# A change to a kernel

A Trainium2 kernel in raw Bass. Each change is traced through the code before it is run; then its result is given, and at the end why.

## The inputs

From the reference program:

~~~python
D_MODEL = 1024
BATCH = 1
SEQ = 512
DEPTH = 2
DEC_BATCH = 8
DEC_SEQ = 1
PAST_LEN = 4096
PAGE_SIZE = 128
N_BRANCH = 4
BR_WIDTH = D_MODEL // N_BRANCH
HEAD_DIM = 64
N_HEADS = BR_WIDTH // HEAD_DIM
RW_H = N_HEADS
RET_H = N_HEADS
GDN_H = N_HEADS
HG_H = N_HEADS
RW_LORA_W = D_MODEL // 16
RW_LORA_A = D_MODEL // 16
RW_LORA_G = D_MODEL // 8
RW_COLS = 3 * BR_WIDTH + RW_LORA_W + RW_LORA_A + RW_LORA_G
RW_GN_EPS = 64e-5
RET_COLS = 4 * BR_WIDTH
ROPE_BASE = 10000.0
GDN_CONV = 4
GDN_CONV_CH = 3 * BR_WIDTH
GDN_COLS = 4 * BR_WIDTH + 2 * GDN_H
HG_COLS = 4 * BR_WIDTH
GATE_COLS = N_BRANCH * D_MODEL
OFF_RET = RW_COLS
OFF_GDN = OFF_RET + RET_COLS
OFF_HG = OFF_GDN + GDN_COLS
OFF_GATE = OFF_HG + HG_COLS
IN_COLS = OFF_GATE + GATE_COLS
D_FF = ((8 * D_MODEL + 3 * 256 - 1) // (3 * 256)) * 256
CHUNK = 64
NORM_EPS = 1e-6
kernel_name = 'hybrid_rwkv7_retnet_gdn_hgrn2_step'
~~~

The reference program's inputs, by name, type and shape:

~~~text
x_prompt: float32 [1, 512, 1024]
x_sample: float32 [8, 1, 1024]
c_prompt: float32 [1, 1024]
c_sample: float32 [8, 1024]
state_rwkv: float32 [2, 8, 4, 64, 64]
state_rwkv_shift: float32 [2, 8, 1, 1024]
state_ret: float32 [2, 8, 4, 64, 64]
state_gdn: float32 [2, 8, 4, 64, 64]
state_gdn_conv: float32 [2, 8, 3, 768]
state_hgrn: float32 [2, 8, 4, 64, 64]
ada_w: float32 [2, 1024, 6144]
ada_b: float32 [2, 6144]
norm_mix_w: float32 [2, 1024]
w_in: float32 [2, 1024, 8200]
rw_mu: float32 [2, 1024]
rw_w0: float32 [2, 256]
rw_w2: float32 [2, 64, 256]
rw_a0: float32 [2, 256]
rw_a2: float32 [2, 64, 256]
rw_g2: float32 [2, 128, 256]
rw_k_k: float32 [2, 256]
rw_k_a: float32 [2, 256]
rw_r_k: float32 [2, 4, 64]
rw_ln_w: float32 [2, 256]
rw_ln_b: float32 [2, 256]
gdn_conv_w: float32 [2, 4, 768]
gdn_a_log: float32 [2, 4]
gdn_dt_bias: float32 [2, 4]
gdn_norm_w: float32 [2, 64]
hg_lb_logits: float32 [2, 256]
hg_norm_w: float32 [2, 256]
w_branch: float32 [2, 4, 256, 1024]
w_out: float32 [2, 1024, 1024]
norm_ffn_w: float32 [2, 1024]
w_gate_up: float32 [2, 1024, 5632]
w_down: float32 [2, 2816, 1024]
final_norm_w: float32 [1024]
~~~

## The kernel

This version passes the check below. Parts that the changes do not touch are left out, as marked.

~~~python
from contextlib import ExitStack
import numpy as np
import concourse.bass as bass
from concourse import mybir
F32 = mybir.dt.float32
F32R = mybir.dt.float32r
U8 = mybir.dt.uint8
ALU = mybir.AluOpType
ACT = mybir.ActivationFunctionType
AX_X = mybir.AxisListType.X
P128 = 128
D = 1024
KT = D // P128
SEQ, DEC = 512, 8
TT = SEQ + DEC
HALF = TT // 2
DEPTH = 2
HD = 64
CH = 128
BLK = 32
# ... lines 21 to 30 left out
HG, RW, GD, RT = range(4)
# ... lines 32 to 44 left out
CONSTS, NCONST = columns(
    ("ident", 128), ("ones", 128), ("blocks", 128), ("rot", 128), ("row0", 128), ("row64", 128), ("incl", 128),
# ... lines 47 to 50 left out
N_ADA = 6 * KT
N_ADA_FIRST = 2 * KT
ADA_STEP = 4
ADA_TILES = ADA_STEP // 2
N_COND = ADA_STEP * P128
# ... lines 56 to 61 stand in the diff
          GD: [10, 10, 8, 8, 4] + [5] * DIAGONAL,
          RT: [8, 4, 8]}
PAIR = {HG: [4] * 6, RW: [3, 3, 3, 3, 4, 4],
# ... lines 65 to 69 left out
def plan_layer():
    def gates(n):
        return [("gate", n, m) for m in range(KT)]
    def project(n):
        return [("proj", n, m) for m in range(8)] + ([("beta", n, 0)] if n == GD else [])
    def with_modulation(n, tasks):
        m = N_ADA_FIRST + ADA_STEP * sum(PARTS_BESIDE[x] for x in range(n))
        first = len(tasks) - 2 * PARTS_BESIDE[n]
        out = tasks[:first]
        for i in range(first, len(tasks), 2):
            out += [("ada", n, m), tasks[i], ("ada", n, m + ADA_TILES), tasks[i + 1], ("turn", n, m)]
# ... lines 81 to 86 left out
    for n in (HG, RW, GD, RT):
        tasks, stages, given, idle = beside[n], STAGES[n], 0, 0
        for i in range(stages):
# ... lines 90 to 94 left out
            if n == RW and i in EARLY_AFTER:
                assert ("beta", GD, 0) in tasks[:given]
                plan.append(("mix", EARLY, EARLY_AFTER[i]))
    return plan + gates(RT)
def first_modulation():
    out = []
    for m in range(0, N_ADA_FIRST, ADA_TILES):
        out.append(("ada", m))
        if m and m % ADA_STEP == 0:
            out.append(("turn", m - ADA_STEP))
    return out + [("turn", N_ADA_FIRST - ADA_STEP)]
def wall_tiles():
    tiles = [("ada", m) for m in range(N_ADA_FIRST)]
    for kind, n, m in plan_layer():
        if kind == "ada":
            tiles += [("ada", m + j) for j in range(ADA_TILES)]
        if kind in ("proj", "gate"):
# ... lines 112 to 117 left out
def beside_inner(layer):
    if layer == DEPTH - 1:
        return {f: [] for f in range(-1, FT + 1)}
    out = {f: [] for f in range(-1, FT + 1)}
    out[-1] = [("ada", 0), ("ada", 2)]
    out[0] = [("turn", 0)]
    for f, m in ((3, 4), (9, 8)):
        out[f], out[f + 2], out[f + 3] = [("ada", m)], [("ada", m + ADA_TILES)], [("turn", m)]
    out[FT] = [("ada", 12), ("ada", 14), ("turn", 12)]
    return out
def wall_uses(layer):
    tiles = wall_tiles()
    coming = {f: [("ada", m + j) for kind, m in x if kind == "ada" for j in range(ADA_TILES)]
              for f, x in beside_inner(layer).items()}
# ... lines 132 to 135 left out
def loads(uses):
    order = list(range(len(uses)))
    for i in range(ADA_TILES, len(uses)):
        if uses[i][0] != "ada" and uses[i - 1][0] == "ada":
            at = order.index(i)
            order[at - ADA_TILES:at + 1] = [i] + order[at - ADA_TILES:at]
    slot, turn, previous = {}, {}, {}
    held, times = [None] * RING, [0] * RING
    for i in order:
        r = min(range(RING), key=lambda r: -1 if held[r] is None else held[r])
        assert held[r] is None or held[r] < i and all(x is not None for x in held)
# ... lines 147 to 149 left out
        turn[i] = times[r]
    return order, slot, turn, previous
class Count:
    def __init__(self):
        self.n = {}
    def next(self, sem):
        self.n[sem.num] = self.n.get(sem.num, 0) + 1
        return self.n[sem.num]
def build(nc, xt, wall, wbranch, wsmall, params, lora, cond, consts, masks, rope, rettab, logits, fnorm, shift,
# ... lines 159 to 161 left out
    with ctx:
        def sb(name, shape, dt=F32):
            return ctx.enter_context(nc.sbuf_tensor(name, shape, dt))
# ... lines 165 to 218 left out
        S = sb("S", [P128, 2, P128])
# ... lines 220 to 237 left out
        mx = ctx.enter_context(nc.psum_tensor("mx", [P128, 4, 512], F32))
        gm = ctx.enter_context(nc.psum_tensor("gm", [P128, 2, 2, 512], F32))
# ... lines 240 to 245 left out
        H_parts, MG_parts, AF_parts = ({"hi": a, "lo": b} for a, b in ((H_hi, H_lo), (MG_hi, MG_lo), (AF_hi, AF_lo)))
# ... lines 247 to 250 left out
        def cst(name):
            a, n = CONSTS[name]
            return CN[:, a:a + n]
# ... lines 254 to 291 left out
        i64b = cst("i64").unsqueeze(1).to_broadcast([P128, 16, HD])
# ... lines 293 to 295 left out
        for name in ["weights_used", "wb_loaded0", "wb_loaded1", "gemm_done", "evac0", "evac1", "gate_used", "gate_ready",
                     "mix_done_v", "mix_done_a", "operands_v", "operands_a", "for_scalar", "for_vector",
# ... lines 298 to 304 left out
        gemm_done, evac = s["gemm_done"], [s["evac0"], s["evac1"]]
        gate_used, gate_ready = s["gate_used"], s["gate_ready"]
        mix_done_v, mix_done_a = s["mix_done_v"], s["mix_done_a"]
        operands_v, operands_a = s["operands_v"], s["operands_a"]
# ... lines 309 to 325 left out
        LG = WK[:, 0, 0, 0:2 * DEPTH].rearrange("p (l t) -> p l t", l=DEPTH)
        LE = WK[:, 0, 0, 16:16 + 2 * DEPTH].rearrange("p (l t) -> p l t", l=DEPTH)
# ... lines 328 to 331 left out
        first = first_modulation()
        first_use, product, shared = [], 0, 0
        for kind, _ in first:
            product += 1
            if kind == "ada":
                shared += 1
                first_use += [(weights_used, shared), (gemm_done, product)]
        sums_after = first.index(("ada", N_ADA_FIRST - 2 * ADA_TILES))
        with nc.Block() as blk:
            @blk.sync
            def _(sp):
                for dst, src in ((CI, cond), (CN[:, :], consts)):
                    sp.dma_start(dst, src).then_inc(cond_loaded, 16)
                for i in range(N_ADA_FIRST):
# ... lines 346 to 352 left out
                        sp.wait_ge(*first_use[i - RING])
                    sp.dma_start(ring[:, i % RING], wall[0, TILE["ada", i]]).then_inc(ring_full[i % RING], 16)
            @blk.tensor
# ... lines 356 to 361 stand in the diff
                    if g >= 2:
                        pe.wait_ge(evac[g % 2], g // 2)
                    out = gm[:, g % 2]
                    if kind == "ada":
                        for i in range(ADA_TILES):
                            pe.wait_ge(ring_full[used % RING], 16 * (used // RING + 1))
                            w = ring[:, used % RING].rearrange("p (j a) m -> p j (a m)", j=2)
                            used += 1
# ... lines 370 to 375 left out
                    else:
                        last = first.index(("ada", m + ADA_TILES))
# ... lines 378 to 384 left out
                    if x == sums_after:
                        pe.wait_ge(squares_ready, 1)
                        for hf in range(2):
                            ins = pe.matmul(mx[:, hf, 0:HALF], cst("ones"), H[:, 0, HALF * hf:HALF * (hf + 1)],
# ... lines 389 to 391 left out
            def _(dve):
# ... lines 393 to 400 left out
                dve.tensor_reduce(PICK[:, :], cst("ident").rearrange("p (c n) -> p n c", c=4), AX_X, ALU.add
# ... lines 402 to 405 left out
                for l in range(1, DEPTH):
                    step(dve.tensor_tensor(top, top, LG[:, l, :], ALU.max))
                for l in range(DEPTH):
# ... lines 409 to 411 left out
                for l in range(1, DEPTH):
# ... lines 413 to 415 left out
                step(dve.tensor_reduce(WK[:, 3, 0, 0:8].rearrange("p (h q) -> p q h", h=2),
                                       cst("ident").rearrange("p (q h x) -> p q h x", h=2, x=SBLK), AX_X, ALU.add))
                step(dve.tensor_reduce(HALVES[:, :], WK[:, 3, 0, 0:8].rearrange("p (h q) -> p h q", h=2), AX_X, ALU.add))
                for l in range(1, DEPTH):
# ... lines 420 to 427 left out
                for kind, m in first:
                    product += 1
                    if kind == "turn":
                        dve.wait_ge(gemm_done, product)
                        dve.transpose(MT9[:, :], gm[:, (product - 1) % 2, 0, 0:P128]).then_inc(evac[(product - 1) % 2], 1)
# ... lines 433 to 437 left out
                    if (kind, m) == ("turn", 0):
# ... lines 439 to 448 left out
            def _(act):
# ... lines 450 to 452 left out
                for x, (kind, m) in enumerate(first):
# ... lines 454 to 458 left out
                    if (kind, m) == ("ada", 0):
                        act.wait_ge(init_step, 2 * DEPTH + 2)
# ... lines 461 to 472 left out
        for layer in range(DEPTH):
# ... lines 474 to 535 left out
            on_scalar = {j for j, (i, _) in enumerate(splits)
# ... lines 537 to 539 left out
            for x, (kind, n, m) in enumerate(plan):
                products += 2 if kind == "gate" else kind != "mix"
                if kind == "gate" and n in (RW, GD):
# ... lines 543 to 549 left out
            def _(sp):
# ... lines 551 to 553 left out
                def load_tile(i):
                    while i in LOADS[loaded[0]:]:
                        x = LOADS[loaded[0]]
                        loaded[0] += 1
                        if PREVIOUS[x] is not None:
                            sp.wait_ge(*last_use[PREVIOUS[x]])
                        tile = TILE[uses[x]]
                        sp.dma_start(ring[:, SLOT[x]], wall[layer + 1, tile] if tile < N_ADA_FIRST else wall_l[tile]
                                     ).then_inc(ring_full[SLOT[x]], 16)
                i, b = 0, 0
                for kind, n, m in plan:
                    if kind == "proj" and (n, m) == (HG, 2):
                        sp.dma_start(wsm[:, :, :], of_layer(wsmall).rearrange("l p k n -> (l p) k n")
                                     ).then_inc(small_loaded, 16)
                    if kind == "proj" and (n, m) == (HG, 4):
                        sp.dma_start(xsave, X[:, :, :]).then_inc(x_saved, 16)
                    if kind == "ada":
                        for _ in range(ADA_TILES):
                            load_tile(i)
                            i += 1
                    if kind in ("proj", "gate"):
                        load_tile(i)
                        i += 1
                    if kind == "gate" and m % 2:
# ... lines 578 to 581 left out
                while i < len(uses):
                    if uses[i] == ("gu", 2 * RING) and layer + 1 < DEPTH:
                        sp.wait_ge(gemm_done, first_inner)
                        for dst, src in ((PR[:, :], params[layer + 1]), (LO[:, :, :], lora[layer + 1]),
                                         (SHI[:, :, :], shift[layer + 1]), (CVI[:, :, :, :], convst[layer + 1])):
# ... lines 587 to 590 left out
            def _(pool):
                zero = cst("zero").unsqueeze(2).to_broadcast([P128, 8, P128])
# ... lines 593 to 619 left out
                            pool.tensor_tensor(MG[:, m, :], MG[:, m, :], GT[:, :], ALU.add).then_inc(gate_used, 1)
                    split(j)
            @blk.tensor
# ... lines 623 to 630 stand in the diff
                    used[0] += 1
                    pe.wait_ge(ring_full[SLOT[i]], 16 * TURN[i])
                    return ring[:, SLOT[i]]
                def bank():
                    g = used[1]
# ... lines 636 to 641 stand in the diff
                    used[0] += 1
                    pe.wait_ge(parts_ready, count.next(parts_ready))
                    return {"hi": w_hi[:, (count.n[parts_ready.num] - 1) // 2 % 2], "lo": ring_lo[:, SLOT[i]]}
                def second_half():
                    pe.wait_ge(parts_ready, count.next(parts_ready))
                def split_product(out, w, src, k, first, last):
                    for a, b in PARTS:
                        for hf in range(2):
                            ins = pe.matmul(out[:, hf, 0:HALF], w[a][:, k, :], src[b][:, k, HALF * hf:HALF * (hf + 1)],
# ... lines 651 to 661 stand in the diff
                        if halved and k == 4:
                            second_half()
                        yield from split_product(out[0:rows], w, src, k, k == 0, k == KT - 1)
                def beta():
# ... lines 666 to 672 stand in the diff
                        pe.wait_ge(wb_loaded[m // 2 % 2], 16 * (2 * n + m // 4 + 1))
                    out = bank()
                    for hf in range(2):
                        for k in range(2):
                            ins = pe.matmul(out[:, hf, 0:HALF], WB[:, m // 2 % 2, m % 2, k, :],
# ... lines 678 to 683 stand in the diff
                    out = bank()
                    for k in range(0, KT // 2, 2):
                        w = ring_tile().rearrange("p (j a) m -> p j (a m)", j=2)
                        for j in range(2):
                            c = (k + j) % 4 * QUARTER
                            ins = pe.matmul(out[c:c + QUARTER, 0, :], CS[:, NMOD * (k0 + k + j):NMOD * (k0 + k + j) + QUARTER], w[:, j, :], start=True,
# ... lines 690 to 695 stand in the diff
                    out = bank()
                    for h in range(2):
                        room = rooms[(m // ADA_TILES + h) % len(rooms)].rearrange("p (j a r) -> p a j r", j=ADA_STEP, a=4)
                        for a in range(4):
                            ins = pe.matmul(out[QUARTER * a:QUARTER * (a + 1), 0, 0:P128], PICK[:, :], room[:, a],
# ... lines 701 to 706 stand in the diff
                begun, finished, due = [0], [0], [0]
                may_begin, mixed = [False], set()
                products_of = [2 if x[0] == "gate" else 1 for x in tasks]
                def begin():
# ... lines 711 to 717 stand in the diff
                    return (i < len(tasks) and may_begin[0] and (tasks[i][0] != "gate" or tasks[i][1] in mixed)
                            and sum(products_of[:i + 1]) <= sum(products_of[:due[0]]) + 2)
                def fill(most=FILL):
                    for _ in range(most):
                        if current[0] is None and may_start():
                            begin()
                        if current[0] is None:
                            break
                        if next(current[0], "end") == "end":
                            current[0] = None
                            finished[0] += 1
                def finish():
                    due[0] += 1
                    if finished[0] >= due[0]:
                        return
                    if current[0] is None:
                        begin()
                    for _ in current[0]:
                        pass
                    current[0] = None
                    finished[0] += 1
                def h_tile(k):
                    pe.wait_ge(operands_v, count.next(operands_v))
                def feature_sums():
                    for hf in range(2):
                        ins = pe.matmul(mx[:, hf, 0:HALF], cst("ones"), H[:, 0, HALF * hf:HALF * (hf + 1)],
                                        start=True, stop=True)
                    ins.then_inc(mix_done_a, 1)
                def over_pair(weights, src):
                    for t in range(2):
                        for hf in range(2):
                            ins = pe.matmul(mx[:, 2 * t + hf, 0:HALF], weights(t), src(t)[:, HALF * hf:HALF * (hf + 1)],
                                            start=True, stop=True)
                    return ins
                def head_sums(src):
                    return over_pair(lambda t: cst("blocks"), lambda t: src[:, t, :])
                def to_tokens(j, src):
                    for t in range(2):
                        for c in range(NC):
                            ins = pe.transpose(mx[:, 2 * j + t, CH * c:CH * (c + 1)], src[:, t, CH * c:CH * (c + 1)],
                                               cst("ident"))
                    return ins
                def scores(j, cp, kk, qq):
                    for t in range(2):
                        for ci in range(2):
                            for e in range(2):
                                c = slice(CH * (2 * cp + ci), CH * (2 * cp + ci + 1))
# ... lines 765 to 781 left out
                def diagonal_scores(kk, qq):
                    for t in range(2):
                        for c in range(NC):
                            for b in range(CH // BLK):
                                for e in range(2):
                                    s = slice(CH * c + BLK * b, CH * c + BLK * (b + 1))
                                    r = slice(HD * e, HD * (e + 1))
                                    x = 1280 + BLK * ((2 * e + t) * NC + c)
# ... lines 790 to 801 stand in the diff
                    operands(FILL_SHORT, operands_a)
                    for u, m, i, j in blocks():
                        ins = pe.matmul(mx[i, 1, BLK * u:BLK * (u + 1)], PRODUCT[j, u, 0:BLK], INVT[j, m, :],
                                        start=True, stop=True)
                        if i.start == 0:
                            ins = pe.matmul(mx[j, 2, BLK * u:BLK * (u + 1)], INVT[j, m, :], PRODUCT[j, u, 0:BLK],
                                            start=True, stop=True)
                    ins.then_inc(mix_done_v, 1)
                    yield
                    top, low = slice(0, 2 * BLK), slice(2 * BLK, 4 * BLK)
                    operands(FILL_SHORT)
                    for u in range(8):
                        ins = pe.matmul(mx[low, 3, HD * u:HD * (u + 1)], LT[top, u, low], TOP[top, u, :], start=True, stop=True)
                    ins.then_inc(mix_done_a, 1)
                    operands(FILL_SHORT, operands_a)
                    for u in range(8):
                        ins = pe.matmul(mx[top, 0, HD * u:HD * (u + 1)], PRODUCT[low, u, :], MT[low, u, low],
                                        start=True, stop=True)
                    ins.then_inc(mix_done_v, 1)
                    yield
                def chunk(n, c, qin, ain):
# ... lines 823 to 828 left out
                    operands(FILL_CHUNK)
                    if n in (RW, GD):
# ... lines 831 to 837 left out
                        operands(FILL_CHUNK)
# ... lines 839 to 841 left out
                        operands(FILL_CHUNK)
                    if c % 2:
                        pe.wait_ge(operands_a, count.next(operands_a))
# ... lines 845 to 851 left out
                    for t in range(2):
                        for tt, e, u, f in heads:
# ... lines 854 to 856 left out
                            if n != GD:
                                row = (2 * e + t) * NC + c % 2 if n == HG else u
                                pe.matmul(o, Vh[:, f:f + HD], kept[:, row, :], start=True, stop=False,
                                          skip_group_check=True)
                            if n in (RW, GD):
                                pe.matmul(o, U[:, f:f + HD], RB[:, u, :], start=n == GD, stop=False,
                                          skip_group_check=True)
                        ins = pe.matmul(mx[:, 2, P128 * t:P128 * (t + 1)], state[:, t, :], qin[:, t, cs], start=False,
                                        stop=True, skip_group_check=True)
                    ins.then_inc(mix_done_a, 1)
# ... lines 867 to 880 stand in the diff
                    ins.then_inc(mix_done_v, 1)
                    yield
                def rms_out():
                    operands()
# ... lines 885 to 887 left out
                def hgrn():
# ... lines 889 to 892 left out
                    operands()
# ... lines 894 to 896 left out
                    for x, lv in enumerate(ORDER):
                        operands()
# ... lines 899 to 909 left out
                    yield from samples(HG)
                    yield from rms_out()
                def rwkv():
                    yield
# ... lines 914 to 927 stand in the diff
                    operands()
                    to_tokens(0, pj(RW, 2))
                    to_tokens(1, pj(RW, 1)).then_inc(mix_done_v, 1)
                    operands()
# ... lines 932 to 934 left out
                    for _ in range(DIAGONAL):
                        yield
                    for cp in range(2):
                        operands()
# ... lines 939 to 949 stand in the diff
                    yield from samples(RW)
                    operands()
                    head_sums(WK[:, 3]).then_inc(mix_done_v, 1)
                    yield
                    operands()
                    head_sums(WK[:, 0]).then_inc(mix_done_a, 1)
# ... lines 956 to 962 stand in the diff
                    yield
                    operands()
                    over_pair(lambda t: CN[0:4, CONSTS["sel"][0] + P128 * t:CONSTS["sel"][0] + P128 * (t + 1)],
                              lambda t: AB[0:4, :]).then_inc(mix_done_v, 1)
                    operands()
# ... lines 968 to 971 left out
                    operands()
# ... lines 973 to 975 left out
                    operands()
                    for t in range(2):
                        for c in range(NC):
                            x = 2 * (t * NC + c)
                            ins = pe.matmul(mx[:, 0, x:x + 2], WK[:, 3, t, CH * c:CH * (c + 1)],
                                            cst("ident")[:, 0:P128:HD], start=True, stop=True)
                    ins.then_inc(mix_done_v, 1)
                    for t in range(2):
                        for e in range(2):
                            for b in range(CH // BLK):
                                s = slice(BLK * b, BLK * (b + 1))
                                pe.matmul(mx[s, 1, CH * (2 * e + t):CH * (2 * e + t + 1)], cst(("row0", "row64")[e])[:, s],
# ... lines 988 to 990 left out
                    for _ in range(DIAGONAL):
                        yield
                    for cp in range(2):
                        operands()
                        for t in range(2):
                            for e in range(2):
                                ins = pe.matmul(mx[:, e, 256 * t:256 * (t + 1)], cst(("row0", "row64")[e]),
                                                WK[:, 3, t, 256 * cp:256 * (cp + 1)], start=True, stop=True)
                        ins.then_inc(mix_done_v, 1)
                        yield
                        operands()
                        scores(0, cp, pj(GD, 1), pj(GD, 0))
                        scores(1, cp, pj(GD, 1), WK[:, 1]).then_inc(mix_done_v, 1)
                        yield
                        yield from inverse(cp)
                        for ci in range(2):
                            chunk(GD, 2 * cp + ci, WK[:, 6], WK[:, 5])
                            yield
                    yield from samples(GD)
# ... lines 1010 to 1019 stand in the diff
                    for cp in range(2):
                        operands()
                        scores(0, cp, pj(RT, 1), pj(RT, 0)).then_inc(mix_done_v, 1)
                        yield
                        for ci in range(2):
                            chunk(RT, 2 * cp + ci, WK[:, 2], None)
                            yield
                    yield from samples(RT)
                    yield from rms_out()
                finish()
                may_begin[0] = True
                mixers = {HG: hgrn(), RW: rwkv(), GD: gdn(), RT: retention()}
                for kind, n, m in plan[1:]:
                    if kind == "mix" and n != EARLY:
                        next(mixers[n])
# ... lines 1035 to 1038 left out
                for m in range(KT):
                    for _ in large(MG_parts, due=None if m else (lambda k: pe.wait_ge(x_ready, k + 1))):
                        pass
                def coming(f):
                    for kind, m in inner[f]:
# ... lines 1044 to 1056 stand in the diff
                    out = bank()
                    for f in range(FT):
                        if i % 8 == 0:
# ... lines 1060 to 1062 left out
                        for a, b in PARTS:
                            for hf in range(2):
                                ins = pe.matmul(out[:, hf, 0:HALF], w[a][:, i % 8, :],
                                                AF_parts[b][:, f, HALF * hf:HALF * (hf + 1)],
# ... lines 1067 to 1073 left out
                if last:
                    for _ in ada(last[0][1]):
# ... lines 1076 to 1078 left out
                if last:
                    for _ in ada(last[1][1]):
                        pass
# ... lines 1082 to 1087 stand in the diff
                g = [0]
                def step(ins, sem=scalar_step):
                    ins.then_inc(sem, 1)
                    act.wait_ge(sem, count.next(sem))
# ... lines 1092 to 1095 left out
                def rsqrt(out, src, scale, eps, sem=for_vector):
                    step(act.activation(out, src, ACT.Ln, scale=scale, bias=cst(eps)))
                    step(act.activation(out, out, ACT.Exp, scale=-0.5), sem)
                def large_done(columns=HALF):
                    g[0] += 1
                    act.wait_ge(gemm_done, g[0])
                    return gm[:, (g[0] - 1) % 2, :, 0:columns], evac[(g[0] - 1) % 2]
# ... lines 1103 to 1107 left out
                def root_mean_square():
                    products()
                    rsqrt(h2(GT[:, :]), mx[:, 0:2, 0:HALF], 1.0 / D, "eps")
# ... lines 1111 to 1129 left out
                def samples(n):
                    step(act.activation(mark[:, :], cst("one")[0:4], ACT.Copy), for_vector)
# ... lines 1132 to 1142 left out
                def take_chunk(c, out):
                    products()
                    step(act.activation(out[:, :, CH * c:CH * (c + 1)],
                                        mx[:, 2, 0:256].rearrange("p (t i) -> p t i", t=2), ACT.Copy), operands_a)
                def inverse():
                    products()
                    for a, sem in ((BLK, scalar_step), (3 * BLK, operands_a)):
                        r = slice(a, a + BLK)
                        step(act.activation(PRODUCT[r, :, 0:BLK], mx[r, 0, 0:8 * BLK].rearrange("p (u i) -> p u i", u=8),
                                            ACT.Copy), sem)
                    yield
                    products()
                    r = slice(2 * BLK, 4 * BLK)
                    step(act.activation(PRODUCT[r, :, :], mx[r, 3, :].rearrange("p (u i) -> p u i", u=8), ACT.Copy),
                         operands_a)
                    yield
                def rms_out(n):
                    products()
                    step(act.activation(q4(WK[:, 1]), quad, ACT.Ln, scale=1.0 / HD, bias=cst("eps")))
# ... lines 1162 to 1166 left out
                def hgrn():
# ... lines 1168 to 1174 left out
                    step(act.activation(WK[:, 1], WK[:, 1], ACT.Ln, bias=cst("one")), for_vector)
# ... lines 1176 to 1378 left out
                for f in range(FT):
                    src, _ = large_done()
# ... lines 1381 to 1406 left out
            def _(dve):
# ... lines 1408 to 1412 left out
                def step(ins, sem=vector_step):
                    ins.then_inc(sem, 1)
                    dve.wait_ge(sem, count.next(sem))
                def issue(ins, sem=vector_step):
                    ins.then_inc(sem, 1)
                    count.next(sem)
# ... lines 1419 to 1426 left out
                def taken(ins, sem):
                    ins.then_inc(sem, 1)
                    dve.wait_ge(sem, (g[0] + 1) // 2)
# ... lines 1430 to 1499 left out
                def take_tokens(which, j, sem=vector_step):
                    step(dve.tensor_copy(TK[:, which].rearrange("p c t i -> p t c i"), tok4[j]), sem)
                def diagonal_inverse(n, blocks, sem):
# ... lines 1503 to 1515 left out
                    step(dve.transpose(ROWS, blocks.rearrange("p u i -> p i u").unsqueeze(2).to_broadcast(
                        [P128, BLK, 2, 4 * NC])), sem)
# ... lines 1518 to 1545 left out
                def inverse(n, cp):
                    def of_pair(x, r):
                        return x[r].rearrange("p (g c) i -> p g c i", c=NC)[:, :, 2 * cp:2 * cp + 2, :]
                    def by_unit(x, r, i):
                        return x[r, :, i].rearrange("p (g c) i -> p g c i", c=2)
                    for b in range(CH // BLK):
                        r = slice(BLK * b, BLK * (b + 1))
                        issue(dve.tensor_copy(by_unit(MT, r, r), of_pair(INVT, r)))
                        if b < 2:
                            issue(dve.tensor_copy(by_unit(TOP, r, r), of_pair(INV, r)))
                    products()
                    for a in (0, 2 * BLK):
                        r = slice(a, a + BLK)
                        issue(ts(MT[r, :, a + BLK:a + 2 * BLK], mx[r, 1, 0:8 * BLK].rearrange("p (u i) -> p u i", u=8),
                                 -1.0, None, MUL))
                    r = slice(BLK, 2 * BLK)
                    step(ts(TOP[r, :, 0:BLK], mx[r, 2, 0:8 * BLK].rearrange("p (u i) -> p u i", u=8), -1.0, None, MUL),
                         operands_v)
                    yield
                    products()
                    top, low = slice(0, 2 * BLK), slice(2 * BLK, 4 * BLK)
                    step(ts(MT[top, :, low], mx[top, 0, :].rearrange("p (u i) -> p u i", u=8), -1.0, None, MUL),
                         operands_v if n == GD else vector_step)
                    if cp:
                        step(dve.memset(mark[:, :], 0.0), state_free)
                    yield
                def chunk(n, c):
# ... lines 1573 to 1597 left out
                    sem = operands_v if c == 1 or (c == 0 and n != RW) or (c == 2 and n != RW) else vector_step
                    issue(stt(then[:, 0, :], now[:, 0, :], CD[:, 0, c:c + 1], ST[:, 0, :], MUL, ADD))
                    step(stt(then[:, 1, :], now[:, 1, :], CD[:, 1, c:c + 1], ST[:, 1, :], MUL, ADD),
                         sem)
# ... lines 1602 to 1803 left out
                def gdn():
# ... lines 1805 to 1842 left out
                    rows, heads = (flat[:, x:x + 512].rearrange("p (u i) -> p u i", i=BLK) for x in (512, 1280))
# ... lines 1844 to 1928 left out
                def add_square(k, sem=vector_step):
                    step(tt(H[:, 0, :], H[:, 0, :], H[:, k, :], ADD), sem)
# ... lines 1931 to 1982 left out
                def split_inner(f, sem):
                    from_scalar()
                    step(tt(AF_lo[:, f, :], AT[:, f % 2, :], AF_hi[:, f, :].bitcast(F32), SUB), sem)
# ... lines 1986 to 2011 left out
        with nc.Block() as blk:
            @blk.vector
            def _(dve):
# ... lines 2015 to 2018 left out
            def _(sp):
# ... lines 2020 to 2078 left out
def kernel(**inputs):
# ... lines 2080 to 2094 left out
    ada = a["ada_w"].reshape(DEPTH, KT // 2, 2, P128, N_ADA // ADA_STEP, N_COND).transpose(0, 4, 1, 3, 2, 5)
    ada = ada.reshape(DEPTH, N_ADA, P128, 8, P128)
# ... lines 2097 to 2102 left out
    for i, (kind, m) in enumerate(wall_tiles()):
# ... lines 2104 to 2143 left out
        args.append(nc.dram_tensor(name, x.shape, mybir.dt.from_np(x.dtype), kind="ExternalInput").ap())
# ... lines 2145 to 2147 left out
        args.append(nc.dram_tensor(name, shape, F32, kind="ExternalOutput").ap())
# ... lines 2149 to 2160 left out
~~~

## The check

Each version is built for the chip and then run in the instruction-level simulator with its race detector on. The run must end, and the outputs must be finite and agree with the reference within bounds. A version can fail by a data race, a semaphore race, a deadlock, NaN or inf, wrong values, a read of memory that it has not written, or a refusal by the build. The simulator fills memory that was never written with NaN and refuses most reads of bytes that still belong to an earlier tile.

## Change 1, to the kernel above

~~~diff
--- before.py
+++ after.py
@@ -56,6 +56,9 @@
 QUARTER = P128 // 4
 FILL, FILL_SHORT, FILL_CHUNK = 30, 12, 8
 PARTS = (("lo", "hi"), ("hi", "lo"), ("hi", "hi"))
+AT_START, AT_END, AT_FFN_NORM, AT_INNER = 14, 6, 22, 7
+AT_TILE = {("proj", 2, 2): 20, ("proj", 2, 5): 7, ("proj", 3, 1): 15, ("proj", 3, 6): 8, ("gate", 2, 0): 7}
+AT_SAMPLES = {0: (0, 0), 1: (24, 5), 2: (0, 5), 3: (2, 0)}
 PARTS_BESIDE = {HG: 4, RW: 2, GD: 0, RT: 2}
 DIAGONAL = 5
 BEFORE = {HG: [12, 8, 8, 8, 8], RW: [7, 11, 7, 12, 10, 10, 8, 8] + [5] * DIAGONAL,
@@ -356,6 +359,8 @@
             def _(pe):
                 used, products = 0, 0
                 pe.wait_ge(cond_ready, 2)
+                for g in range(2):
+                    pe.matmul(gm[:, g, 1, HALF:HALF + P128], cst("blocks"), cst("ident"), start=True, stop=True)
                 for x, (kind, m) in enumerate(first):
                     g = products
                     products += 1
@@ -623,8 +628,15 @@
             def _(pe):
                 count = Count()
                 used = [0, 0]
-                def operands(most=FILL, sem=operands_v):
+                bank_open = [False]
+                def keep_busy(n, out=None):
+                    if out is None and bank_open[0]:
+                        out = gm[:, (used[1] - 1) % 2, 1, HALF:HALF + P128]
+                    for _ in range(n if out is not None else 0):
+                        pe.matmul(out, cst("blocks"), cst("ident"), start=False, stop=False, skip_group_check=True)
+                def operands(most=FILL, sem=operands_v, busy=0):
                     fill(most)
+                    keep_busy(busy)
                     pe.wait_ge(sem, count.next(sem))
                 def ring_tile():
                     i = used[0]
@@ -636,6 +648,7 @@
                     used[1] += 1
                     if g >= 2:
                         pe.wait_ge(evac[g % 2], g // 2)
+                    bank_open[0] = True
                     return gm[:, g % 2]
                 def split_tile():
                     i = used[0]
@@ -651,11 +664,13 @@
                                             start=first and a == "lo", stop=last and a == b)
                             if last and (a, b, hf) == ("hi", "hi", 1):
                                 ins.then_inc(gemm_done, 1)
+                                bank_open[0] = False
                             yield ins
-                def large(src, w=None, rows=P128, due=None):
+                def large(src, w=None, rows=P128, due=None, busy=0):
                     halved = w is None
+                    out = bank()
+                    keep_busy(busy)
                     w = w or split_tile()
-                    out = bank()
                     for k in range(KT):
                         if due:
                             due(k)
@@ -666,7 +681,7 @@
                     pe.wait_ge(beta_split, 2)
                     yield from large(H_parts, {"hi": wsm_hi, "lo": wsm_lo}, 64)
                 def gate(n, m):
-                    yield from large(H_parts)
+                    yield from large(H_parts, busy=AT_TILE.get(("gate", n, m), 0))
                     if m == 0:
                         pe.wait_ge(branch_ready, count.next(branch_ready))
                     if m % 2 == 0:
@@ -678,6 +693,7 @@
                                             Y[:, k, HALF * hf:HALF * (hf + 1)], start=k == 0, stop=k == 1)
                             if (hf, k) == (1, 1):
                                 ins.then_inc(gemm_done, 1)
+                                bank_open[0] = False
                             yield
                 def ada(m):
                     k0 = KT // 2 * (m // ADA_TILES % 2)
@@ -690,6 +706,7 @@
                                             stop=True)
                             if j:
                                 ins.then_inc(gemm_done if k + j == KT // 2 - 1 else weights_used, 1)
+                            bank_open[0] = k + j < KT // 2 - 1
                             yield
                             yield
                 def turn(rooms, m):
@@ -701,6 +718,7 @@
                                             start=h == 0, stop=h == 1)
                         if h:
                             ins.then_inc(gemm_done, 1)
+                            bank_open[0] = False
                         yield
                 tasks = [x for x in plan if x[0] != "mix"]
                 current = [None]
@@ -711,7 +729,8 @@
                     kind, n, m = tasks[begun[0]]
                     begun[0] += 1
                     first = begun[0] == 1
-                    current[0] = {"proj": lambda: large(H_parts, due=h_tile if first else None), "beta": beta,
+                    current[0] = {"proj": lambda: large(H_parts, due=h_tile if first else None,
+                                                              busy=AT_START if first else AT_TILE.get((kind, n, m), 0)), "beta": beta,
                                   "gate": lambda: gate(n, m), "ada": lambda: ada(m), "turn": lambda: turn(AD[n], m)}[kind]()
                 def may_start():
                     i = begun[0]
@@ -790,12 +809,12 @@
                                     ins = pe.matmul(flat[BLK * b:BLK * (b + 1), x:x + BLK], kk[r, t, s], qq[r, t, s],
                                                     start=True, stop=True)
                     return ins
-                def inverse(cp):
+                def inverse(cp, busy=0):
                     def blocks():
                         for u in range(8):
                             for a in (0, 2 * BLK):
                                 yield u, u // 2 * NC + 2 * cp + u % 2, slice(a, a + BLK), slice(a + BLK, a + 2 * BLK)
-                    operands(FILL_SHORT)
+                    operands(FILL_SHORT, busy=busy)
                     for u, m, i, j in blocks():
                         ins = pe.matmul(mx[j, 0, BLK * u:BLK * (u + 1)], LT[i, u, j], INV[i, m, :], start=True, stop=True)
                     ins.then_inc(mix_done_a, 1)
@@ -867,14 +886,14 @@
                     if c % 2:
                         operands(FILL_SHORT, operands_a)
                 def samples(n):
-                    operands()
+                    operands(busy=AT_SAMPLES[n][0])
                     for j in ([0, 1] if n in (RW, GD) else [1]):
                         for k in range(2):
                             x = (TA, TB)[j][:, 8 * k:8 * k + 8, :].rearrange("p b v -> p (b v)")
                             ins = pe.matmul(mx[:, 2 * j + k, :], cst("blocks"), x, start=True, stop=True)
                     ins.then_inc(mix_done_v, 1)
                     yield
-                    operands()
+                    operands(busy=AT_SAMPLES[n][1])
                     for k in range(2):
                         x = TA[:, 8 * k:8 * k + 8, :].rearrange("p b v -> p (b v)")
                         ins = pe.matmul(mx[:, k, :], cst("blocks"), x, start=True, stop=True)
@@ -914,14 +933,14 @@
                     yield
                     yield
                     for k, t in ((0, 6), (1, 6), (2, 7)):
-                        operands(FILL, operands_a)
+                        operands(FILL, operands_a, busy=0 if k else 8)
                         over_pair(lambda tt: LO[:, k, P128 * tt:P128 * (tt + 1)],
                                   lambda tt: PJ[:, 1, t, :]).then_inc(mix_done_a, 1)
                     yield
                     operands()
                     head_sums(WK[:, 4]).then_inc(mix_done_a, 1)
                     yield
-                    operands()
+                    operands(busy=21)
                     head_sums(WK[:, 4]).then_inc(mix_done_v, 1)
                     yield
                     yield
@@ -939,11 +958,11 @@
                         scores(0, cp, pj(RW, 1), WK[:, 6])
                         scores(1, cp, WK[:, 1], WK[:, 6]).then_inc(mix_done_v, 1)
                         yield
-                        operands()
+                        operands(busy=4 if cp else 21)
                         scores(0, cp, pj(RW, 1), WK[:, 0])
                         scores(1, cp, WK[:, 1], WK[:, 0]).then_inc(mix_done_v, 1)
                         yield
-                        yield from inverse(cp)
+                        yield from inverse(cp, 4 if cp else 0)
                         for ci in range(2):
                             chunk(RW, 2 * cp + ci, WK[:, 6], WK[:, 0])
                             yield
@@ -956,7 +975,7 @@
                     yield
                     yield
                 def gdn():
-                    operands()
+                    operands(busy=22)
                     head_sums(WK[:, 0]).then_inc(mix_done_a, 1)
                     operands(sem=operands_a)
                     head_sums(WK[:, 1]).then_inc(mix_done_a, 1)
@@ -1010,10 +1029,10 @@
                     yield from rms_out()
                 def retention():
                     for j in range(2):
-                        operands()
+                        operands(busy=0 if j else 24)
                         over_pair(lambda t: cst("rot"), lambda t: pj(RT, j)[:, t, :]).then_inc(mix_done_v, 1)
                         yield
-                    operands()
+                    operands(busy=9)
                     to_tokens(0, pj(RT, 2))
                     to_tokens(1, WK[:, 3]).then_inc(mix_done_v, 1)
                     yield
@@ -1044,13 +1063,17 @@
                         for _ in ada(m) if kind == "ada" else turn(AD_COMING, m):
                             pass
                 coming(-1)
+                if layer + 1 == DEPTH:
+                    keep_busy(AT_FFN_NORM, mx[:, 3, 0:P128])
                 pe.wait_ge(operands_v, count.next(operands_v))
                 feature_sums()
+                keep_busy(AT_FFN_NORM, mx[:, 3, 0:P128])
                 for m in range(2 * FT):
                     for _ in large(H_parts, due=None if m else h_tile):
                         pass
                     if m % 2:
                         coming(m // 2)
+                keep_busy(AT_INNER, mx[:, 3, 0:P128])
                 pe.wait_ge(x_ready, KT + 1)
                 i, w = 0, None
                 for m in range(KT):
@@ -1082,6 +1105,7 @@
                     pe.wait_ge(evac[(used[1] - 1) % 2], (used[1] + 1) // 2)
                     for _ in turn(AD_COMING, last[2][1]):
                         pass
+                    keep_busy(AT_END, mx[:, 3, 0:P128])
             @blk.scalar
             def _(act):
                 count = Count()
~~~

### Trace

1. The diff, in order.
 - New constants: `AT_*` counts and dicts.
 - First block, PE: two matmuls of `blocks` by `ident` into `gm[:, g, 1, 260:388]`, after `cond_ready`.
 - Layer block: `bank_open`, `keep_busy`, a `busy` argument on `operands`. The default target is columns 260:388 of bank 1 of the newest `gm` buffer.
 - `bank()` sets the flag; `split_product`, `gate`, `ada` and `turn` clear it.
 - `large`: `bank()` and filler now precede `split_tile()`.
 - `begin`, `gate`, `inverse`, `samples`, `rwkv`, `gdn`, `retention`: busy counts.
 - FFN part and end: filler into `mx[:, 3, 0:128]`.

2. Shapes and legality. `HALF` = 520/2 = 260, so the filler covers fp32 columns 260 to 387 of a 512-column bank, bytes 1040 to 1551 of 2048. Both operands are 128-wide slices of `CN`, so the output is [128,128]. `cst("blocks")` already serves as stationary operand in `samples`, and `cst("ident")[:, 0:P128:HD]` as moving operand in the GD code. PE reads SBUF and writes PSUM, which is allowed, and the output stays in one bank.

3. First writes. Could `start=False` add onto unwritten PSUM? The first block writes columns 260:388 of bank 1 of both `gm` buffers with `start=True`. `first` holds only ada and turn tasks; the printed layer code of these uses half 0 alone. The later filler finds either a set bit over finite data, or a clear bit and overwrites. The seed closes this for both buffers.

4. Is `CN` loaded before that seed? PE waits `cond_ready` at 2. DVE reads `cst("ident")` to make `PICK`, which PE needs; the exact increment lines are left out. Two increments gating PE on prepared inputs fit that use, but the printed lines do not prove the link. No fault is visible.

5. Accumulation state inside an open `large`. At k=0 the `lo` part has `start=True` for hf 0 and 1; all later parts have `start=False`. Filler between yields goes to the hf=1 bank. The Trainium skill's PSUM page says a matmul without the first flag clears nothing and sets bits only on its own columns, quadrant-wide. Columns 260:388 are disjoint from 0:260, so partial sums and their bits survive. What about filler falling between the hf=0 and hf=1 starts at k=0? The hf=1 start then clears the whole bank's bits, but only the filler's bits are lost, and the next filler overwrites. A `start=True` filler would have broken sums; none is used here. `skip_group_check=True` is the form already used in `chunk`.

6. For `beta`, output is partitions 0:64, filler is 0:128. Column disjointness covers this as well. For an open `ada` or `turn`, products use `[..., 0, :]` or `[..., 0, 0:P128]`, bank 0, while filler uses bank 1. Their group in bank 0 is untouched.

7. Can filler hit a bank being read? `bank()` for g waits `evac[g % 2] >= g // 2`: g=2 needs 1, g=3 needs 1, g=10 needs 5. So the former product in that buffer has been released before any filler. At the far end, the flag must drop with the last matmul.
 - `split_product`: last is (`hi`,`hi`,1); `gemm_done` and `bank_open[0] = False` come together before the yield.
 - `gate`: its second `bank()` opens again; the flag drops at (hf,k)=(1,1), the last trip.
 - `ada`: k=0,2 and j=0,1 give k+j=0,1,2,3; the flag is True, True, True, False, and `gemm_done` is on 3.
 - `turn`: dropped at h=1, before that yield.
 Every filler on an open bank is therefore issued ahead of the signalling matmul. The tensor engine page says matmuls start and complete in program order, so completion of the last also covers filler.

8. The FFN down product calls `bank()`, and no clear is printed for it. Does a stale True flag harm anything? Filler after that point is the `AT_END` call, with an explicit `out`, and `bank_open` is made afresh per layer. `operands(busy=...)` belongs to the mixers, which run earlier. Harmless.

9. When no bank is open, `out` stays None and `range(0)` runs; no filler is issued. `out is not None` is tested on an AP by identity, so nothing is compared elementwise.

10. The wait order in `large`. Before: `parts_ready`, then evac. After: evac, filler, then `parts_ready`. No PE increment stands between the two waits in either version, so PE leaves the pair under the same conjunction and no new cycle arises. `used[0]` and `used[1]` are separate counters, so slots and evac values stay as they were. `second_half()` still takes the next `parts_ready` count at k=4.

11. First product of a layer: `AT_START` = 14 fillers at g=0, with no evac wait and now before `parts_ready` and `h_tile`. Could a reader of `gm[:, 0, 1]` from the previous block still run? Product counters `g` and `used` restart in each layer block, and the first block consumes its products in its own `for kind, m in first` loop; the work lies in separate `nc.Block()`s. No printed read of `gm` crosses such a boundary. DVE's loop reads only `gm[..., 0, 0:P128]` for turns there.

12. Readers of the filler columns: `large_done(columns=HALF)` gives 0:260. A 512-wide take would serve ada in bank 0. No printed reader uses bank 1 beyond 260.

13. `mx[:, 3, 0:128]`. Its previous contents come from RT's `samples` and `rms_out`, where four banks are written and ACT reads `quad`. Is that read finished? The Y result follows it, and `gate(RT, 0)` waits `branch_ready` before its Y product; eight MG products follow with `x_ready` waits. The increment of `branch_ready` is left out, but it must follow Y, which depends on the `quad` read. The bank was written in the mixers, so no unwritten bytes are added to.

14. Filler after `feature_sums`: ACT's `root_mean_square` reads `mx[:, 0:2, 0:HALF]`, banks 0 and 1, while PE writes bank 3. Those are distinct banks, so the collision rule is not met. `AT_INNER` and `AT_END` also use bank 3, and no printed FFN step reads it. The next layer starts behind a block boundary, and its mixers start fresh groups.

15. Names and keys: `HG, RW, GD, RT` = 0..3, and `AT_SAMPLES` has all four. `busy` in `begin` is evaluated while `[kind]()` is called, so the closure holds the current task. `inverse(cp)` from `gdn` takes busy 0. `operands(FILL, operands_a, busy=...)` matches the signature. In the first block, loop variable `g` is reassigned at once.

16. Weighing. No added matmul touches a column anyone is shown to read, none carries a start flag in a live group, and the moved wait is neutral. The riskiest access is filler in an open `gm` bank, closed by `bank_open[0] = False` beside each `gemm_done` increment of the mixer tasks and by the evac wait in `bank()`. Next is bank 3 of `mx`, closed by `branch_ready` and the bank split. The forecast is a pass, with a small remainder for left-out readers of `mx` bank 3 and for `cond_ready`.

Verdict before the run: it passes the check (chance of passing: 88 in 100).

### Result

The version passed the check.

## Why change 1 passed

A near version failed with a data race:

~~~text
PsumBankConflict: PSUM bank conflict (core 0): Activation READ(gm) and the earlier PE WRITE(gm) both use PSUM bank 7, partitions 0-31, and nothing orders them: the earlier instruction is PE instruction #603 and engine Activation is only synchronized with PE instructions through #592.
Prior Instruction I-2059 :  PE Matmult out=[dt.float32@gm_set+1796:[[2048, 128], [1, 128]]] in=[dt.float32@CN_set:[[1372, 128], [1, 128]], dt.float32@CN_set+256:[[1372, 128], [1, 128]]] start_tensor_calc=True stop_tensor_calc=True tile_size=(128, 128) tile_position=(0, 0) 
[cut]
~~~

From that version to this one (the hunks that bear on the fault; 5 others are left out):

~~~diff
--- before.py
+++ after.py
@@ -629,7 +629,10 @@
                 count = Count()
                 used = [0, 0]
-                def keep_busy(n):
-                    for _ in range(n):
-                        pe.matmul(gm[:, used[1] % 2, 1, HALF:HALF + P128], cst("blocks"), cst("ident"), start=True, stop=True)
+                bank_open = [False]
+                def keep_busy(n, out=None):
+                    if out is None and bank_open[0]:
+                        out = gm[:, (used[1] - 1) % 2, 1, HALF:HALF + P128]
+                    for _ in range(n if out is not None else 0):
+                        pe.matmul(out, cst("blocks"), cst("ident"), start=False, stop=False, skip_group_check=True)
                 def operands(most=FILL, sem=operands_v, busy=0):
                     fill(most)
@@ -646,4 +649,5 @@
                     if g >= 2:
                         pe.wait_ge(evac[g % 2], g // 2)
+                    bank_open[0] = True
                     return gm[:, g % 2]
                 def split_tile():
@@ -661,9 +665,11 @@
                             if last and (a, b, hf) == ("hi", "hi", 1):
                                 ins.then_inc(gemm_done, 1)
+                                bank_open[0] = False
                             yield ins
-                def large(src, w=None, rows=P128, due=None):
+                def large(src, w=None, rows=P128, due=None, busy=0):
                     halved = w is None
+                    out = bank()
+                    keep_busy(busy)
                     w = w or split_tile()
-                    out = bank()
                     for k in range(KT):
                         if due:
@@ -688,4 +694,5 @@
                             if (hf, k) == (1, 1):
                                 ins.then_inc(gemm_done, 1)
+                                bank_open[0] = False
                             yield
                 def ada(m):
@@ -700,4 +707,5 @@
                             if j:
                                 ins.then_inc(gemm_done if k + j == KT // 2 - 1 else weights_used, 1)
+                            bank_open[0] = k + j < KT // 2 - 1
                             yield
                             yield
@@ -711,4 +719,5 @@
                         if h:
                             ins.then_inc(gemm_done, 1)
+                            bank_open[0] = False
                         yield
                 tasks = [x for x in plan if x[0] != "mix"]
@@ -719,8 +728,8 @@
                 def begin():
                     kind, n, m = tasks[begun[0]]
-                    keep_busy(AT_TASK.get((kind, n, m), 0))
                     begun[0] += 1
                     first = begun[0] == 1
-                    current[0] = {"proj": lambda: large(H_parts, due=h_tile if first else None), "beta": beta,
+                    current[0] = {"proj": lambda: large(H_parts, due=h_tile if first else None,
+                                                              busy=AT_START if first else AT_TILE.get((kind, n, m), 0)), "beta": beta,
                                   "gate": lambda: gate(n, m), "ada": lambda: ada(m), "turn": lambda: turn(AD[n], m)}[kind]()
                 def may_start():
@@ -1037,5 +1046,4 @@
                     yield from samples(RT)
                     yield from rms_out()
-                keep_busy(AT_START)
                 finish()
                 may_begin[0] = True
@@ -1057,8 +1065,8 @@
                 coming(-1)
                 if layer + 1 == DEPTH:
-                    keep_busy(AT_FFN_NORM)
+                    keep_busy(AT_FFN_NORM, mx[:, 3, 0:P128])
                 pe.wait_ge(operands_v, count.next(operands_v))
                 feature_sums()
-                keep_busy(AT_FFN_NORM)
+                keep_busy(AT_FFN_NORM, mx[:, 3, 0:P128])
                 for m in range(2 * FT):
                     for _ in large(H_parts, due=None if m else h_tile):
~~~

The easiest place to break is filler written into a `gm` buffer that another engine is still reading. The near version did this. Its `keep_busy` wrote `gm[:, used[1] % 2, 1, HALF:HALF + P128]`, the buffer that the next `bank()` would hand out, before that call's `pe.wait_ge(evac[g % 2], g // 2)`.

The message fits. Offset 1796 is 3·512 + 260, so the buffer is 1, half 1, column 260, in bank 7, with both start and stop set. Activation read `gm` there, ordered after PE only through #592, while the filler was #603. Columns 260:388 are not in the product, but the conflict counts by bank. Which call issued #603 is not printed; likely one ahead of a `bank()`.

The passing version takes `(used[1] - 1) % 2`, the buffer already granted, and only while `bank_open[0]` holds. `bank()` sets the flag after the evac wait. Beside each `gemm_done` increment of the mixer tasks the flag drops, so every filler precedes the signalling matmul. `large` now calls `bank()` before `keep_busy(busy)`. Filler outside a product goes to `mx[:, 3, 0:P128]`.

Sums survive because `start=False` clears no bits and the columns are disjoint; the Trainium skill's PSUM page states that rule. Its rule of one engine per bank and quadrant agrees with the message.

The trace in hindsight. The forecast was right. Step 7 decided it: evac wait before filler, flag dropped with the last matmul, and matmuls completing in program order. Step 5 closed the accumulation risk. One sentence of step 16 says too much: that no added matmul touches a column anyone is shown to read. The printed `inverse` on ACT reads `mx[r, 3, :]`, which takes in columns 0:128 of the bank that the later filler writes; what keeps the two apart is their order in the layer, as step 13 argues, and not the columns. 

Some steps rested on left-out lines: step 4 on who increments `cond_ready`, step 11 on readers of `gm` across the block boundary, step 13 on the `branch_ready` increment and the definition of `quad`, and steps 12 and 14 on unprinted readers. For the simulated run the pass settles these doubts: no race, unwritten read or wrong value arose from them. It settles nothing about a chip, which is not run.

To carry over. When dummy matmuls are added to keep the tensor engine busy, check that each lands in a PSUM bank already granted by its release wait and ahead of the matmul that signals the reader. Unused columns of a bank give no protection against another engine's access to that bank, and in the bank of an open accumulation the filler must not carry a start flag.
